# A change to a kernel

A Trainium2 kernel in Tile. Each change is traced through the code before it is run; then its result is given, and at the end why.

## The inputs

From the reference program:

~~~python
D_MODEL = 1024
BATCH = 1
SEQ = 2048
DEPTH = 2
DEC_BATCH = 1
DEC_SEQ = 64
PAST_LEN = 256
CHUNK = 64
HEAD_DIM = 64
N_HEADS_A = 16
N_KV_A = 2
WINDOW_A = 128
PAST_CHUNKS_A = WINDOW_A // CHUNK
N_HEADS_B = 16
PAST_CHUNKS_B = 8
REL_CLIP_B = 128
T5_BUCKETS = 32
T5_MAX_DIST = 128
WIDTH_A = N_HEADS_A * HEAD_DIM
WIDTH_B = N_HEADS_B * HEAD_DIM
IN_A = 2 * WIDTH_A + 2 * N_KV_A * HEAD_DIM
IN_B = 2 * WIDTH_B + 2 * N_HEADS_B * HEAD_DIM
EPS = 1e-6
NEG_INF = -1e30
kernel_name = 'hybrid_streaming_swa_sink_chunkband_step'
_drawn_inputs = setup_inputs
def setup_inputs(seed: int = 0) -> dict:
    key = jax.random.key(seed)
    ks = jax.random.split(key, 20)
    f32 = jnp.float32
    la = min(WINDOW_A, PAST_LEN)
    lb = min(PAST_CHUNKS_B * CHUNK, PAST_LEN)
    nrm = lambda k, shape, s=1.0: (jax.random.normal(k, shape, f32) * s).astype(f32)
    return {
        'x_prompt': nrm(ks[0], (BATCH, SEQ, D_MODEL)),
        'x_sample': nrm(ks[1], (DEC_BATCH, DEC_SEQ, D_MODEL)),
        'cache_k_a': nrm(ks[2], (DEC_BATCH, la, N_KV_A, HEAD_DIM)),
        'cache_v_a': nrm(ks[3], (DEC_BATCH, la, N_KV_A, HEAD_DIM)),
        'cache_k_b': nrm(ks[4], (DEC_BATCH, lb, N_HEADS_B, HEAD_DIM)),
        'cache_v_b': nrm(ks[5], (DEC_BATCH, lb, N_HEADS_B, HEAD_DIM)),
        't5_table': nrm(ks[6], (T5_BUCKETS, N_HEADS_A), 0.3),
        'norm_a': 1.0 + nrm(ks[7], (D_MODEL,), 0.02),
        'w_in_a': nrm(ks[8], (D_MODEL, IN_A), D_MODEL ** -0.5),
        'q_norm_a': 1.0 + nrm(ks[9], (HEAD_DIM,), 0.02),
        'k_norm_a': 1.0 + nrm(ks[10], (HEAD_DIM,), 0.02),
        'sinks_a': nrm(ks[11], (N_HEADS_A,), 0.5),
        'w_out_a': nrm(ks[12], (WIDTH_A, D_MODEL), WIDTH_A ** -0.5),
        'norm_b': 1.0 + nrm(ks[13], (D_MODEL,), 0.02),
        'w_in_b': nrm(ks[14], (D_MODEL, IN_B), D_MODEL ** -0.5),
        'q_norm_b': 1.0 + nrm(ks[15], (HEAD_DIM,), 0.02),
        'k_norm_b': 1.0 + nrm(ks[16], (HEAD_DIM,), 0.02),
        'rel_bias_b': nrm(ks[17], (N_HEADS_B, 2 * REL_CLIP_B + 1), 0.3),
        'w_out_b': nrm(ks[18], (WIDTH_B, D_MODEL), WIDTH_B ** -0.5),
    }
def setup_inputs(seed=0):
    import zlib
    import numpy as np
    out = dict(_drawn_inputs(seed))
    spreads = {}
    factors = {'t5_table': 2.804,
     'norm_a': 2.834,
     'q_norm_a': 8.0,
     'sinks_a': 64.0,
     'norm_b': 2.726,
     'q_norm_b': 8.0,
     'rel_bias_b': 4.377}
    for name, (base, spread) in spreads.items():
        noise = np.random.default_rng([zlib.crc32(name.encode()), seed]).standard_normal(out[name].shape)
        drawn = base * np.exp(spread * noise) if base else spread * noise
        out[name] = __import__('jax').numpy.asarray(drawn.astype(out[name].dtype))
    for name, factor in factors.items():
        out[name] = (out[name] * factor).astype(out[name].dtype)
    return out
~~~

## The kernel

This version passes the check below. Parts that the changes do not touch are left out, as marked.

~~~python
import math
from contextlib import ExitStack
import concourse.bass as bass
import concourse.tile as tile
from concourse import mybir
from concourse.masks import make_identity
from concourse._compat import with_exitstack
F32 = mybir.dt.float32
F32R = mybir.dt.float32r
F16 = mybir.dt.float16
I32 = mybir.dt.int32
AF = mybir.ActivationFunctionType
ALU = mybir.AluOpType
AX = mybir.AxisListType
P = 128
D = 1024
KC = 8
SEQ = 2048
TS = 64
TOK = SEQ + TS
UT = 256
NU = SEQ // UT
NT = SEQ // P
NO = 8
OT = TOK // NO
HD = 64
CA = 128
CB = 256
EPS = 1e-6
BIG = 1e30
VL = 383
WB = 3
XB = 4
XN = 7
EARLY = 3
MORE = 4.7
WN = 12
AVG_A = 5.02
AL, AP_ = 0.7, 4
BL, BP_ = 1.8, 4
FR = 0.6
KEEP = [1, 1] + [0] * (NU - 1)
PACE_B = 2.45
PACE_S = 2.9
QY = 1
NS = 4
HB, WB_, PB, VB = 2.0 ** 10, 2.0 ** 14, 2.0 ** 14, 16.0
LAG = 4
HALF = 5 * 2 * P
TURNED = (0,)
# ... lines 51 to 83 left out
):
    nc = tc.nc
    cp = ctx.enter_context(tc.tile_pool(name="cp", bufs=1))
    sb = ctx.enter_context(tc.tile_pool(name="sb", bufs=2))
    pp = ctx.enter_context(tc.tile_pool(name="pp", bufs=2, space=bass.MemoryType.PSUM))
    dr = ctx.enter_context(tc.tile_pool(name="dr", bufs=1, space=bass.MemoryType.DRAM))
    uid = [0]
    def const(shape, name, dt=F32):
        return cp.tile(shape, dt, tag=name, name=name)
    def t(tag, shape, bufs=2, dt=F32):
        uid[0] += 1
        return sb.tile(shape, dt, tag=tag, name=f"{tag}_{uid[0]}", bufs=bufs)
    def psum(tag, cols, bufs, pool=None):
        uid[0] += 1
        return (pool or pp).tile([P, cols], F32, tag=tag, name=f"{tag}_{uid[0]}", bufs=bufs)
# ... lines 99 to 124 left out
    held = {}
    def times(dst, a, c):
        nc.vector.tensor_scalar(dst, a, c, 1.0, op0=ALU.mult, op1=ALU.mult)
    def exponent(dst, a):
        nc.vector.tensor_scalar(
            dst.bitcast(I32), a.bitcast(I32), 0x7F800000, None, op0=ALU.bitwise_and
        )
# ... lines 132 to 168 left out
    S_W, C_B, G_B, H_B = (lambda h, i=i: scl[:, h, i : i + 1] for i in range(4))
    S_WO, S_OG, C_O = (scl[:, 8, i : i + 1] for i in range(3))
    row = const([P, 64], "scrow")[0:1]
    scanned, pending = [], []
    def scan_source(i):
        if i < 64:
            return w_in_b[i // 8, i % 8 // 2, :, i % 2, :]
        if i < 80:
            return w_o_b[(i - 64) // 8, i % 8 // 2, :, i % 2, :]
        return cv_b[2 * (i - 80) : 2 * (i - 80) + 2].rearrange("e p c h d -> p e (c h d)")
    def scan(i=None):
        if pending:
            j, raw = pending.pop()
            nc.vector.tensor_reduce(
                most[:, j : j + 1], raw, axis=AX.X, op=ALU.max, apply_absolute_value=True
            )
            scanned.append(j)
        if i is not None:
            raw = t("scan", [P, 512], 2)
            dst = raw if i < 80 else raw.rearrange("p (e c) -> p e c", e=2)
            behind(load(dst, scan_source(i)).ins, held["last"])
            pending.append((i, raw))
    def largest(j, a, b):
        assert set(range(a, b)) <= set(scanned)
        nc.vector.tensor_reduce(
            top[:, j : j + 1], most[:, a:b], axis=AX.X, op=ALU.max, apply_absolute_value=True
        )
    def across(a, b):
        ps = psum("tp", 512, 1)
        for j in range(a, b):
            nc.tensor.transpose(ps[0:1, (j - a) * P : (j - a + 1) * P], top[:, j : j + 1], ident)
        nc.vector.tensor_reduce(
            row[:, a:b], ps[0:1, 0 : (b - a) * P].rearrange("p (j q) -> p j q", j=b - a),
            axis=AX.X, op=ALU.max,
        )
        nc.vector.tensor_scalar(row[:, a:b], row[:, a:b], 1e-12, 1.0, op0=ALU.max, op1=ALU.mult)
    def powers(m, e, r):
        nc.vector.tensor_scalar(
            e.bitcast(I32), m.bitcast(I32), 0x7F800000, None, op0=ALU.bitwise_and
        )
        nc.vector.reciprocal(r, e)
    def everywhere(h, o):
        w = o.shape[1]
        ps = psum("tp", 512, 1)
        nc.tensor.matmul(ps[:, :w], ones[0:1, 0:1].to_broadcast([1, P]), o, start=True, stop=True)
        nc.vector.tensor_copy(scl[:, h, :w], ps[:, :w])
        if 0 < h < 8 and len(TURNED) == 1:
            r = scl[halves[TURNED[0]], h, 2:3]
            times(r, r, PB)
    def input_top(h):
        mv = most[:, 8 * h : 8 * h + 8]
        nc.vector.tensor_tensor(mv, mv, gain[:, 1, :], op=ALU.mult)
        largest(h, 8 * h, 8 * h + 8)
    def input_across(h):
        across(h, h + 1)
        e, r, o = row[:, 16:17], row[:, 17:18], row[:, 20:24]
        powers(row[:, h : h + 1], e, r)
        times(o[:, 0:1], r, WB_)
        times(o[:, 1:2], e, 1 / (HB * WB_))
        times(o[:, 2:3], o[:, 1:2], 0.5 / VB if h > 0 and len(TURNED) == 2 else 0.5 / (VB * PB))
        nc.vector.tensor_tensor(o[:, 2:3], o[:, 2:3], e, op=ALU.mult)
        times(o[:, 3:4], o[:, 1:2], 0.5)
    def input_scales(h):
        everywhere(h, row[:, 20:24])
        nc.vector.tensor_scalar(gsb[:, h], gain[:, 1, :], S_W(h), 1.0, op0=ALU.mult, op1=ALU.mult)
    def output_top():
        largest(8, 64, 80)
        largest(9, 80, 84)
# ... lines 237 to 252 left out
    def output_scales():
        everywhere(8, row[:, 32:35])
    def scale_work(hp, u, e):
        at = 2 * u + e
# ... lines 257 to 275 left out
    vec = dr.tile([2, 16, VL], F32, tag="vec", name="vec")
    skew = dr.tile([2, 16, P, VL], F32, tag="skew", name="skew")
    def behind(x, anchor):
        tc.add_manual_dep(
            x, anchor.name,
            mybir.DependencyInfo(mybir.DependencyClass.NoSync, mybir.DependencyReason.DATA),
            reason="order",
        )
    def bias_vectors_a():
        oh = held["oh"]
        ps = psum("tp", 512, 1)
        nc.tensor.matmul(ps[:16, :VL], tab[:32, :16], oh[:32, :VL], start=True, stop=True)
        held["va"] = va = t("row", [P, VL], 2)
        times(va[:16, :VL], ps[:16, :VL], nup[:16, 0:1])
    def bias_vectors_b():
        held["vb"] = vb = t("res", [P, 2 * OT], 2)
        vr = t("res", [P, 2 * OT], 2)
        load(vr[:16, :257], rel_rev)
        nc.vector.memset(vb[:16, 0:127], 0.0)
        nc.vector.tensor_scalar(
            vb[:16, 127:383], vr[:16, 0:256], vr[:16, 0:1], 1.0, op0=ALU.subtract, op1=ALU.mult
        )
        times(vb[:16, 127:383], vb[:16, 127:383], nup[:16, 1:2])
    def keep(layer):
        store(vec[layer], held[("va", "vb")[layer]][:16, :VL])
    def spread(layer, q):
        for h in range(4 * q, 4 * q + 4):
            row = t("row", [P, VL], 2)
            ld = load(row, vec[layer, h].partition_broadcast(P))
            st = store(skew[layer, h], row)
            if layer or q:
                behind(ld.ins, held["last"])
                behind(st.ins, held["last"])
    BT = const([P, 3 * 640], "BT")
# ... lines 310 to 338 left out
    def copy_caches(i):
        dst, src, n = (
            (ka_s, ck_a_rows[0], 64), (va_s, ck_a_rows[1], 64),
            (kb_s, ck_b_rows[0], 192), (vb_s, ck_b_rows[1], 192),
        )[i]
        behind(store(dst[0:n, :], src[64 : 64 + n, :]).ins, held["last"])
# ... lines 345 to 347 left out
    og = [dr.tile([P, KC, TOK], F32, tag=n, name=n) for n in ("oga", "ogb")]
    x1 = dr.tile([P, KC, TOK], F32, tag="x1", name="x1")
    xs = [dr.tile([P, 2 * KC * TOK], dt, tag=n, name=n) for n, dt in (("xsa", F32), ("xsb", F16))]
    def wide(x):
        return x if x.dtype == F16 else x.bitcast(F32)
    class Item:
        pass
    class Background:
        def __init__(self):
            self.queue, self.anchors, self.cost, self.lazy = [], {}, 0.0, False
        def put(self, cost, fn, urgent=False, lazy=False, weights=False):
            it = Item()
            it.fn, it.cost, it.urgent, it.weights = fn, cost, urgent, weights
            if urgent:
                self.queue.insert(sum(q.urgent for q in self.queue), it)
            else:
                self.queue.append(it)
            self.cost += cost
            if not (self.lazy or lazy):
                self.run(it)
            return it
        def anchor(self, *instructions):
            for r in instructions:
                self.anchors[r.ins.engine] = r.ins
        def run(self, it):
            if it.fn is None:
                return
            fn, it.fn = it.fn, None
            self.queue.remove(it)
            self.cost -= it.cost
            traced = nc.cur_bb.bb.instructions
            start = len(traced)
            fn()
            for x in traced[start:]:
                a = self.anchors.get(x.engine)
                if a is not None and self.lazy:
                    tc.add_manual_dep(
                        x, a.name,
                        mybir.DependencyInfo(mybir.DependencyClass.NoSync, mybir.DependencyReason.DATA),
                        reason="background",
                    )
        def drain(self, budget, most=KC):
            for it in list(self.queue):
                if budget <= 0:
                    break
                if it.fn is None or it.weights and most == 0:
                    continue
                most -= it.weights
                budget -= it.cost
                self.run(it)
        def share(self, least, parts, few):
            left = sum(it.weights for it in self.queue)
            self.drain(max(least, self.cost / parts), 1 if left <= few else 2)
    bg = Background()
    halves = [slice(0, 64), slice(64, 128)]
    def load_weights(g, *specs, scale=None):
        dt = F32R if scale is None else F16
        chunks, raws = [], []
        for src, C in specs:
            J = 512 // C
# ... lines 408 to 451 left out
        ws, todo = [], []
# ... lines 453 to 459 left out
        def emit(m=len(chunks)):
            while len(raws) < min(WB + spare, len(chunks)):
                fetch()
            for _ in range(min(m, len(todo))):
                i, w = todo.pop(0)
                w.item = bg.put(0.66, split(i, w), lazy=filler.n > 0, weights=True)
        return ws, fetch, emit
    def weights_of(w, k):
        wt, j = w[k]
        bg.run(wt.item)
        return wt.h[:, j, :], wt.l[:, j, :]
    def parts_of(xx, T, joint):
        if joint:
            return xx[:, : 4 * T].rearrange("p (k s) -> p k s", k=2), None
        v = xx[:, : 4 * T].rearrange("p (e k s) -> p e k s", e=2, k=2)
        return v[:, 0], v[:, 1]
    def load_act(
        src, o, T, squares=False, joint=False, lead=None, cache=None, cached=False, dt=F32R,
        rows=None, scale=None,
# ... lines 479 to 482 left out
        def kept(c):
            return cache[:, o * 2 * KC + 4 * c * T : o * 2 * KC + 4 * (c + 1) * T]
        def place(c):
            if dt == F32R:
                return t("xx", [P, 4 * OT], XN, dt)
            if c % 2 == 0:
                x.pair = t("xx", [P, 8 * OT], XN, dt)
            return x.pair[:, 4 * T * (c % 2) : 4 * T * (c % 2 + 1)]
# ... lines 491 to 504 left out
        def fetch():
            c = len(raws)
            if c < 4:
                raw = t("xraw", [P, 2 * OT], XB)
                rv = raw[:, : 2 * T].rearrange("p (k s) -> p k s", k=2)
                held["last"] = load(rv, src[:, 2 * c : 2 * c + 2, o : o + T]).ins
                raws.append(rv)
# ... lines 512 to 572 left out
    def halve(tt, w):
        nc.gpsimd.tensor_tensor(nhalf[:, tt : tt + w], rr[0][:, tt : tt + w], mhalf[:, :w], op=ALU.mult)
    def token_scales(unit, x, ps):
        for q, q2 in zip(x.items, x.squares):
            bg.run(q)
            bg.run(q2)
        part = x.sum[0]
        _, T, tiles = unit
        sums_to_scales(0, tiles[0][0], [part[:, i * P : (i + 1) * P] for i in range(len(tiles))], ps)
    def sums_to_scales(layer, tt, parts, ps):
        w = len(parts)
        for i, part in enumerate(parts):
            nc.tensor.matmul(ps[:, 2 * i : 2 * i + 2], part, ones, start=True, stop=True)
        v = t("ms", [P, 8])
        nc.vector.tensor_scalar(
# ... lines 588 to 597 left out
    def token_rows(unit):
        _, T, tiles = unit
        ps = psum("tp", 512, 1)
        for i, (tt, _, _) in enumerate(tiles):
            nc.tensor.matmul(
                ps[:, i * P : (i + 1) * P], rr[1][:, tt : tt + 1].to_broadcast([P, P]), ident,
                start=True, stop=True,
            )
        rows = t("rows", [P, UT], 1)
        nc.vector.tensor_scalar(rows[:, :T], ps[:, :T], HB, 1.0, op0=ALU.mult, op1=ALU.mult)
        return rows
    def row_scales(unit):
        _, T, tiles = unit
        w = len(tiles)
        tt = tiles[0][0]
        acc = t("ms", [P, 8])
        for i, (_, t0, n) in enumerate(tiles):
            r0 = (tt + i) * P
            for h in range(2):
# ... lines 617 to 629 left out
    def project(tile_, xc, w, C, res, ps=None):
        tt, t0, n = tile_
        ps = ps or psum("pj", 512, 2)
        for k in range(KC):
            wh, wl = weights_of(w, k)
# ... lines 635 to 649 left out
    def gate_of(ps, scale, g, one=1.0):
        W = g.shape[1]
        e = t("e", [P, 256], 1)[:, :W]
        held["evac"] = nc.scalar.activation(e, ps, AF.Tanh, scale=scale).ins
        nc.vector.scalar_tensor_tensor(g, e, one, ps, op0=ALU.add, op1=ALU.mult)
# ... lines 655 to 686 left out
    def evacuate_sample(hp, ps, g):
        a = t("pa", [P, 384], 4)
        lo, hi = halves
        pieces = [
            (a[lo, 0:128], 0), (a[hi, 0:128], 128), (a[lo, 256:384], 256),
            (g[lo, 0:HD], 384), (g[hi, 0:HD], 384 + HD),
        ]
        sc = C_B(hp)
        low = t("res", [P, 2 * OT], 2)[lo, 0:512]
        nc.scalar.activation(low, ps[hi], AF.Identity, scale=sc[hi])
        def sums():
            for d, c in pieces:
                w = d.shape[1]
                nc.vector.scalar_tensor_tensor(
                    d, ps[lo, c : c + w], sc[lo], low[:, c : c + w], op0=ALU.mult, op1=ALU.add
                )
            split_v(TS, a[lo, 256:384], VS[:, 2])
        return a, bg.put(1.6, sums, True)
    def head_norm(n, src, spread=True):
        H = src.shape[1] // HD
# ... lines 707 to 726 left out
        def scale():
            fv = f[0][:n, :H]
            sv = src.rearrange("p (h d) -> p h d", d=HD)
            nc.vector.tensor_tensor(sv, sv, fv.unsqueeze(2).to_broadcast([n, H, HD]), op=ALU.mult)
        return [bg.put(0.15 * H, squares, True), bg.put(0.1 * H, scale, True)]
    def gate(n, g):
        def fn():
            W = g.shape[1]
            e = t("sq", [P, 256], 2)
            nc.scalar.activation(e[:n, :W], g, AF.Tanh, scale=0.5)
            nc.vector.scalar_tensor_tensor(g, e[:n, :W], 1.0, g, op0=ALU.add, op1=ALU.mult)
        return [bg.put(0.3, fn)]
    def split_v(n, src, vt):
        sv = src.rearrange("p (h d) -> p h d", d=HD)
        nc.scalar.copy(vt[:n, :, 0:HD], sv)
        nc.gpsimd.tensor_tensor(vt[:n, :, HD:P], sv, vt[:n, :, 0:HD].bitcast(F32), op=ALU.subtract)
    def store_kv(layer, rows, kn, v, kdst, vdst):
        def fn():
            ko = t("ko", [P, 2 * HD], 1)
            nc.gpsimd.tensor_tensor(ko[rows], kn, kgr[rows, layer, :], op=ALU.mult)
            if layer:
                held["later"].append(lambda: (store(kdst, ko[rows]), store(vdst, v)))
            else:
                store(kdst, ko[rows])
                store(vdst, v)
        return bg.put(0.1, fn)
    KA = const([P, SEQ], "KA", F16)
    KB = const([P, SEQ], "KB", F16)
    VT = t("values", [P, NT, 2, P], 1, F32R)
    KSA = const([P, CB + TS], "KSA", F32R)
    KSB = const([P, CB + TS], "KSB", F32R)
    VS = const([P, 3, 2, P], "VS", F32R)
    def split_to(dst_hi, dst_lo, src, scale=None):
        if scale is None:
            a = nc.scalar.copy(dst_hi, src)
            b = nc.vector.tensor_tensor(dst_lo, src, wide(dst_hi), op=ALU.subtract)
        else:
            a = nc.scalar.activation(dst_hi, src, AF.Identity, scale=scale)
            b = nc.vector.scalar_tensor_tensor(
                dst_lo, src, scale, wide(dst_hi), op0=ALU.mult, op1=ALU.subtract
            )
        return a, b
    def split_at(x, c):
        return x[:, :c], x[:, c:]
# ... lines 771 to 786 left out
    def transpose(out, in_):
        n = in_.shape[0]
        nc.tensor.transpose(out, in_, ident[:n, :n])
    QS = const([P, 4, P], "QS", F32R)
    Q2 = [const([P, 512], f"q2_{i}", F16) for i in range(2)]
    turn = [0]
    def zero(x):
        nc.gpsimd.memset(x.bitcast(F32), 0.0)
# ... lines 795 to 798 left out
    def low_queries():
        turn[0] += 1
        return Q2[turn[0] % 2]
    class Filler:
        def __init__(self):
            self.jobs, self.n, self.gen, self.done, self.total = [], -1, None, 0.0, 0.0
            self.attending = False
        def add(self, prefetch, weights, gen, early=True):
            j = Item()
            j.prefetch, j.weights, j.gen, j.early = prefetch, weights, gen, early
            self.jobs.append(j)
        def step(self):
            if self.gen is None:
# ... lines 812 to 817 left out
                for q in self.x.items:
                    bg.run(q)
                if self.n + 1 < len(self.jobs):
                    nxt = self.jobs[self.n + 1]
# ... lines 822 to 834 left out
            if not self.attending:
                bg.drain(FR * c)
            return True
        def to(self, mark):
            while self.done < mark - 0.01 and self.step():
                pass
    filler = Filler()
    finished = {}
    def layer_a():
# ... lines 844 to 846 left out
        def add_unit(qd, place, unit):
            u, T, tiles = unit
            mine = []
            for tl in tiles:
                it = Item()
                it.qd, it.unit, it.tile, it.ready, it.todo = qd, unit, tl, False, []
                mine.append(it)
            items.extend(mine)
# ... lines 855 to 867 left out
            def weights(*m):
                if qd not in st.emit:
                    (st.w[qd],), _, st.emit[qd] = load_weights(0, (w_qg_a[qd], 512))
                st.emit[qd](*m)
                if qd == 0:
                    for q in st.x[0, 0].squares:
                        bg.run(q)
            def take_kv(it, ps):
                tt, t0, n = it.tile
                last = u == NU
                it.kv = pr = evacuate(0, tt, n, ps, 256, 0)
                kn, v = pr[:n, 0:128], pr[:n, 128:256]
                split_v(n, v, VS[:, 1] if last else VT[:, tt])
                it.knorm = head_norm(n, kn, False)
                if last:
                    it.knorm.append(store_kv(0, slice(0, n), kn, v, ka_s[64:128, :], va_s[64:128, :]))
                elif tt == NT - 1:
                    it.knorm.append(store_kv(0, slice(0, n), kn, v, ka_p, va_p))
            def take_qg(it, ps):
                tt, t0, n = it.tile
                it.pr, it.gate = evacuate(0, tt, n, ps, 512, 256)
                it.todo += head_norm(n, it.pr[:n, 0:256], qd > 0)
                if n < P:
                    it.todo += gate(n, it.gate[:n])
                it.ready = True
            def both(gens):
                left, c = list(gens), [0.0] * len(gens)
                while left:
                    for g in list(left):
                        try:
                            yield next(g)
                        except StopIteration as e:
                            c[left.index(g)] = e.value
                            left.remove(g)
                return c
            def first():
                xc = st.x.pop((qd, u))
                pk = [psum("o", 512, 1), psum_a("sa", 512, 4)]
                kvs, qgs = [[], []], [[], []]
                yield from both([project(it.tile, xc, st.wkv, 256, o, ps) for it, o, ps in zip(mine, kvs, pk)])
                bias_vectors_a()
                keep(0)
                yield 2 * 3 * 256 / 2400
                for i, c in enumerate(both([project(it.tile, xc, st.w[qd], 512, o) for it, o in zip(mine, qgs)])):
                    if i == 7:
                        token_scales(unit, xc, psum("tp", 512, 1))
                        for it, o in zip(mine, kvs):
                            take_kv(it, o[0])
# ... lines 916 to 921 left out
            def gen():
# ... lines 923 to 930 left out
                for it in mine:
                    if qd == 0 and not heads_up:
                        out = []
                        c = yield from project(it.tile, xc, st.wkv, 256, out)
                        if u == 1 and it is mine[0]:
                            token_scales(unit, xc, psum("o", 512, 1))
                        take_kv(it, out[0])
                        if u == 1:
# ... lines 939 to 962 left out
        for qd in range(4):
            for place, unit in enumerate(order[2:5] + order[:2] + order[5:] if qd == 1 else order):
                add_unit(qd, place, unit)
        def keys(it):
            for q in it.knorm:
                bg.run(q)
            tt, t0, n = it.tile
            tp = psum_a("sa", 512, 4)[:, :n]
            transpose(tp, it.kv[:n, 0:128])
            gk = (kf, ksc)[it.unit[0] == NU][:, 0:1]
            if it.unit[0] == NU:
                kd = [a[:, CA : CA + TS] for a in (KSA, KSB)]
            else:
                kd = [a[:, tt * P : (tt + 1) * P] for a in (KA, KB)]
            for kk, rows in zip(kd, halves):
                nc.scalar.activation(kk[0:64], tp[rows], AF.Identity, scale=gk[rows])
            for kk, rows in zip(kd, halves):
                nc.vector.scalar_tensor_tensor(
                    kk[64:128], tp[rows], gk[rows], wide(kk[0:64]),
                    op0=ALU.mult, op1=ALU.subtract,
                )
        def turned(it, done):
            tp = psum("tp", 512, 1)
            if it is not None:
                for q in it.todo:
                    bg.run(q)
                for j in range(2):
                    n = it.tile[2]
                    transpose(tp[:, j * n : (j + 1) * n], it.pr[:n, j * P : (j + 1) * P])
            if done is not None:
                for j in range(2):
                    m = done.tile[2]
                    transpose(tp[:, 256 + j * m : 256 + (j + 1) * m], done.G[:m, j * P : (j + 1) * P])
            if it is not None:
                queries(it, tp[:, : 2 * n])
            if done is not None:
                done.gt = gate_t(tp[:, 256 : 256 + 2 * m].rearrange("p (j s) -> p j s", j=2), m)
            if it is not None:
                lows(it)
        def queries(it, tp):
            n = it.tile[2]
            if it.unit[0] == NU:
# ... lines 1005 to 1010 left out
            d2 = [q2.rearrange("p (j e) s -> p j e s", e=2)[0:64, :, hh, :n] for hh in range(2)]
            src = [tp[r].rearrange("p (j s) -> p j s", j=2) for r in halves]
            for hh, rows in enumerate(halves):
                nc.scalar.activation(d1[hh][rows], src[hh], AF.Identity, scale=gq[rows, 0:1])
            it.todo = []
            it.low = d1, d2, src, gq
        def lows(it):
            d1, d2, src, gq = it.low
            for hh, rows in enumerate(halves):
                nc.vector.scalar_tensor_tensor(
                    d2[hh], src[hh], gq[rows, 0:1], wide(d1[hh][rows]),
                    op0=ALU.mult, op1=ALU.subtract,
                )
            for hh, rows in enumerate(halves):
                if it in items[-3:]:
                    nc.scalar.activation(d1[hh][halves[1 - hh]], src[hh], AF.Identity, scale=gq[rows, 0:1])
                else:
                    load(wide(d1[hh][halves[1 - hh]]), wide(d1[hh][rows]))
        def scores(it):
            for q in it.todo:
                bg.run(q)
            qd = it.qd
            u = it.unit[0]
# ... lines 1034 to 1040 left out
            K = (KA, KB)[kv]
            if u == NU:
                K = (KSA, KSB)[kv]
# ... lines 1044 to 1053 left out
            for h in range(4):
                if h % 2 == 0:
                    S = psum_a("sa", 512, 4)
                    Sv += [S[:, 0:256], S[:, 256:512]]
                nc.tensor.matmul(Sv[h][:n, :nk], it.q1[:, h, :n], keys_, start=True, stop=False)
                nc.tensor.matmul(Sv[h][:n, :nk], it.q2[:, h, :n], keys_, start=False, stop=True)
            it.nm = nm = t("nm", [P, 4], 3)
            it.sm = sm = t("sm", [P, 4], 3)
# ... lines 1062 to 1091 left out
        def values(it):
# ... lines 1093 to 1097 left out
            for c, (vt, kn) in enumerate(it.vts):
                PT = psum_a("sa", 512, 4)
# ... lines 1100 to 1105 left out
        def outputs(it):
# ... lines 1107 to 1109 left out
            O = psum("o", 512, 1)
            m = len(it.vts)
            for c, (vt, kn) in enumerate(it.vts):
                nc.tensor.matmul(O[:, : 4 * n], vt, hi[c], start=c == 0, stop=False)
                nc.tensor.matmul(O[:, : 4 * n], vt, lo[c], start=False, stop=c == m - 1)
# ... lines 1115 to 1122 left out
        def pipeline():
            N = len(items)
            for i in range(-3, N + 1):
# ... lines 1126 to 1130 left out
                if 0 <= i < N:
                    scores(items[i])
                    if i == N - 1:
                        held["scored"] = True
                    bg.share(AL, AP_, 3)
                filler.to(c0 + 0.3 * (end - c0))
# ... lines 1137 to 1150 left out
    def gate_t(GT, n, scale=0.5):
        J = GT.shape[1]
        gt = t("gt", [P, 256], 1)
        gtv = gt[:, : J * n].rearrange("p (j s) -> p j s", j=J)
        nc.scalar.activation(gtv, GT, AF.Identity, scale=scale)
        return gtv
    held["later"] = []
    def finish_pairs(Ov, gtv, n, dst, later=False):
        J = gtv.shape[1]
        o1 = t("o1", [P, 256])
        o1v = o1[:, : J * n].rearrange("p (j s) -> p j s", j=J)
        for hh, rows in enumerate(halves):
            nc.scalar.copy(o1v[rows], Ov[64:128, :, hh, :])
        for hh, rows in enumerate(halves):
            nc.vector.tensor_tensor(o1v[rows], Ov[0:64, :, hh, :], o1v[rows], op=ALU.add)
        nc.gpsimd.tensor_tensor(o1v, gtv, o1v, op=ALU.mult)
# ... lines 1167 to 1170 left out
    def layer_b():
# ... lines 1172 to 1174 left out
        def add_unit(hp, unit):
# ... lines 1176 to 1181 left out
            def prefetch():
                for j in range(NO):
                    assert finished["x1", j] == 2 or j * OT >= u * UT + T
                rows = None if hp else token_rows(unit)
                st.x[hp, u] = x = load_act(
                    x1, u * UT, T, False, T == TS, None, xs[1], hp > 0, F16, rows
                )
                return x
            def weights(*m):
                if hp not in st.emit:
                    (st.w[hp],), _, st.emit[hp] = load_weights(1, (w_in_b[hp], 512), scale=gsb[:, hp])
                st.emit[hp](*m)
            def gen():
                xc = st.x.pop((hp, u))
                it.prs, it.todo = [], []
                it.gate = t("pb", [P, 2, P], 5)
                if "VH" not in held:
# ... lines 1199 to 1202 left out
                    held["turn"] = 0
                for e, (tt, t0, n) in enumerate(tiles):
                    out = []
                    c = yield from project((tt, t0, n), xc, st.w[hp], 512, out)
                    if last:
                        pr, sums = evacuate_sample(hp, out[0], it.gate[:, e])
                        it.prs.append(pr)
                        v, kn = pr[:n, 256:384], pr[n:, 0:128]
                        it.todo += [sums] + head_norm(P, pr[:, 0:128]) + gate(P, it.gate[:, e, 0:HD])
                        it.todo.append(
                            store_kv(1, slice(n, P), kn, v, kb_s[192:256, cols], vb_s[192:256, cols])
                        )
                        it.ready = True
                        yield c
                        continue
                    pr = evacuate_b(hp, tt, out[0], it.gate[:, e])
                    it.prs.append(pr)
                    v, kn = pr[:n, 256:384], pr[:n, 128:256]
                    it.todo += head_norm(n, pr[:n, 0:256])
                    if it is its[0] and e == 0:
                        block_scales(TOK - OT)
                    if tt >= NT - 4:
                        o = (tt - (NT - 4)) * P
                        it.todo.append(
                            store_kv(1, slice(0, P), kn, v, kb_p[o : o + P, cols], vb_p[o : o + P, cols])
                        )
# ... lines 1229 to 1234 left out
        for hp in range(8):
            for unit in order:
                add_unit(hp, unit)
        def queries(it):
            for q in it.todo:
                bg.run(q)
            u, T, tiles = it.unit
            sample = u == NU
            gk, gq = ((kf, qf), (ksc, qsc))[sample]
            gk, gq = gk[:, 1:2], gq[:, 1:2]
            if u == 1:
                load_cache(ckt_b[it.hp], cv_b[it.hp], CB, True)
            tp = psum("tp", 512, 1)
            if u == NU:
                transpose(tp[:, 0:P], it.prs[0][:, 0:P])
                kd = [a[:, CB : CB + TS] for a in (KSA, KSB)]
                q1, q2 = ([QS[:, 2 * e + hh, hh * T : hh * T + T] for hh in range(2)] for e in range(2))
            else:
                for pr, (tt, t0, n) in zip(it.prs, tiles):
                    for j in range(2):
                        transpose(tp[:, j * T + t0 : j * T + t0 + n], pr[:n, j * P : (j + 1) * P])
                it.q1 = t("q1", [P, 2, UT], 2, F16)
                it.q2 = low_queries().rearrange("p (h s) -> p h s", h=2)
                kd = [a[:, u * UT : (u + 1) * UT] for a in (KA, KB)]
                q1, q2 = ([q[:, hh] for hh in range(2)] for q in (it.q1, it.q2))
            qt = [tp[r, 0:T] for r in halves]
            kt = [tp[r, T : 2 * T] for r in halves]
            for hh, rows in enumerate(halves):
                nc.scalar.activation(q1[hh][rows], qt[hh], AF.Identity, scale=gq[rows])
                nc.scalar.activation(kd[hh][rows], kt[hh], AF.Identity, scale=gk[rows])
            def copies():
                for hh, rows in enumerate(halves):
                    load(wide(q1[hh][halves[1 - hh]]), wide(q1[hh][rows]))
            if it not in its[-2:]:
                held["later"].append(copies)
            def low(hh, rows):
                def fn():
                    nc.vector.scalar_tensor_tensor(
                        q2[hh][rows], qt[hh], gq[rows], wide(q1[hh][rows]),
                        op0=ALU.mult, op1=ALU.subtract,
                    )
                    nc.vector.scalar_tensor_tensor(
                        kd[hh][halves[1 - hh]], kt[hh], gk[rows], wide(kd[hh][rows]),
                        op0=ALU.mult, op1=ALU.subtract,
                    )
                    if it in its[-2:]:
                        nc.scalar.activation(
                            q1[hh][halves[1 - hh]], qt[hh], AF.Identity, scale=gq[rows]
                        )
                return fn
            it.todo = [bg.put(1.0, low(hh, rows), True) for hh, rows in enumerate(halves)]
        def scores(it, i, h):
            u, T, tiles = it.unit
            hp = it.hp
            if hp not in st.bias:
                st.bias[hp] = [bias_tile(1, 2 * hp + e) for e in range(2)]
            tt, t0, n = tiles[i]
            if i == 0 and h == 0:
                for q in it.todo:
                    bg.run(q)
                it.sm = t("sm", [P, 4], 3)
                it.nm = t("nm", [P, 4], 3)
                it.p, it.ph, it.pl = {}, {}, {}
                it.base = 0 if u == NU else max(tt - 4, 0)
            S = psum_b("sb", 1024, 2)
            it.p[i, h] = p = t("p", [P, 640], 3)
            if u == NU:
                n, nk, o, w = P, CB + TS, 0, 1
                nc.gpsimd.memset(p[:, nk : 3 * P], 0.0)
                for e in range(4):
                    nc.tensor.matmul(
                        S[:, :nk], QS[:, 2 * (e % 2) + e // 2], (KSA, KSB)[e // 2], start=e == 0, stop=e == 3
                    )
                soft = [(r, st.bias[hp][e][r, b0 : b0 + nk], 0) for e, (r, b0) in enumerate(zip(halves, (256, 320)))]
            else:
                kt0 = max(tt - 4, 0)
                K, k0, nk, w = (KA, KB)[h], kt0 * P, (tt - kt0 + 1) * P, 4
                near, b0 = max(nk - 256, 0), 640 - nk
                o = 512 - near
                for c0, c1 in ((0, near), (near, nk)):
                    if c0 == c1:
                        continue
                    kk = K[:, k0 + c0 : k0 + c1]
                    dst = S[:n, o + c0 : o + c1]
                    nc.tensor.matmul(dst, it.q1[:, h, t0 : t0 + n], kk, start=True, stop=False)
                    nc.tensor.matmul(dst, it.q2[:, h, t0 : t0 + n], kk, start=False, stop=True)
                soft = [(slice(0, n), st.bias[hp][h][:, b0 : b0 + nk], 2 * i + h)]
            for r, b, c in soft:
                mi = nc.vector.tensor_tensor_reduce(
                    out=p[r, :nk], in0=S[r, o : o + nk], in1=b,
                    op0=ALU.add, op1=ALU.min, scale=down[r, 1:2], scalar=3e38, accum_out=it.nm[r, c : c + 1],
                )
            if turned(it, h):
                nc.vector.tensor_scalar(
                    it.nm[:, c : c + 1], it.nm[:, c : c + 1], math.log(PB), 1.0,
                    op0=ALU.add, op1=ALU.mult,
# ... lines 1331 to 1353 left out
        def turned(it, h):
            return it.unit[0] != NU and it.hp > 0 and h in TURNED
        def parts(it, i, h, p, m):
            held["turn"] = r = (held["turn"] + 1) % 3
            it.two = it.two if i else {}
            it.two[i] = two = held["two"][:, 5 * r : 5 * r + m]
            pv = p.rearrange("p (c q) -> p c q", q=P)[:, :m]
            hi = nc.scalar.copy(two[:, :, 0, :], pv)
            lo = nc.gpsimd.tensor_tensor(two[:, :, 1, :], pv, two[:, :, 0, :], op=ALU.subtract)
            bg.anchor(hi, lo)
            it.two[i] = two.rearrange("p c l q -> p (c l q)")
        def turn_p(it, i, h, two):
            if i == 0:
                it.ph[h] = t("pt", [P, 2 * HALF], 2, F16)
            m = two.shape[1]
            nc.sync.dma_start_transpose(
                it.ph[h][:, HALF * i : HALF * i + m].rearrange("p (c q) -> p c q", q=P), two
            )
        def values(it, i, h, short):
# ... lines 1373 to 1383 left out
            PT = psum_b("sb", 1024, 2)
# ... lines 1385 to 1395 left out
        def then(it, i, h):
            late = it.hp > 0 and len(TURNED)
            if it.unit[0] == NU:
                return [
# ... lines 1400 to 1403 left out
            if turned(it, h):
                two = it.two[i]
                todo = [(1, "call", lambda: turn_p(it, i, h, two))]
                return todo + [(LAG, "call", lambda: turned_products(it, h))] * last
            return [(1, "values", (it, i, h))] + [(2 + late, "products", (it, h))] * last
        def sample_outputs(it):
            O = psum("o", 512, 1)
            for c in range(3):
                vs = VS[:, c].rearrange("p h d -> p (h d)")
                nc.tensor.matmul(O[:, 0:256], it.ph[0][:, c, 0:P], vs, start=c == 0, stop=False)
                nc.tensor.matmul(O[:, 0:256], it.pl[0][:, c, 0:P], vs, start=False, stop=c == 2)
            it.o = o = t("o1", [P, 256])[:, 0:HD]
            for hh, r in enumerate(halves):
                nc.scalar.copy(o[r], O[r, hh * P : hh * P + HD])
            for hh, r in enumerate(halves):
                nc.vector.tensor_tensor(o[r], O[r, hh * P + HD : (hh + 1) * P], o[r], op=ALU.add)
            nc.gpsimd.tensor_tensor(o, it.G[:, 0:HD], o, op=ALU.mult)
        def sample_turned(it):
            tp = psum("o", 512, 1)
            transpose(tp[0:HD, 0:P], it.o)
            o = t("o1", [P, 256])[:, 0:TS]
            for hh, r in enumerate(halves):
                nc.scalar.activation(o[r], tp[0:HD, hh * TS : (hh + 1) * TS], AF.Identity, scale=0.5)
            store(og[1][:, it.hp, SEQ:TOK], o)
            finished[1, NU] = finished.get((1, NU), 0) + 1
        def turned_products(it, h):
            u, T, tiles = it.unit
            ta, tb = tiles[0][0], tiles[1][0]
            ka, kb = max(ta - 4, 0), max(tb - 4, 0)
            if h == 0:
                it.O = psum("o", 512, 1)
            def moving(kt, low):
                if kt > ta:
                    return it.ph[h][:, HALF + 2 * P * (kt - kb) + P * low :][:, :P], P, UT
                c = it.ph[h][:, 2 * P * (kt - ka) + P * low :][:, :P]
                if kt < kb:
                    return c, 0, P
                return (
                    bass.AP(
                        tensor=c.tensor, offset=c.offset,
                        ap=[c.ap[0], [HALF - 2 * P * (kb - ka), 2], c.ap[-1]],
                    ),
                    0, UT,
                )
            for kt in [kb] + [k for k in range(ka, tb + 1) if k != kb]:
                for low in range(2):
                    x, q0, q1_ = moving(kt, low)
                    nc.tensor.matmul(
                        it.O[:, h * T + q0 : h * T + q1_], held["VH"][:, kt, h], x,
                        start=kt == kb and not low, stop=kt == tb and low == 1,
                    )
            if h == 1:
                gates(it)
                finish(it)
        def gates(it):
            u, T, tiles = it.unit
            n = tiles[0][2]
            GT = psum_b("sb", 1024, 2) if it.hp and len(TURNED) else psum("tp", 512, 1)
            for e, (_, t0, _) in enumerate(tiles):
                transpose(GT[:, t0 : t0 + n], it.G[:n, e * P : (e + 1) * P])
            it.gt = gate_t(GT[:, :T].rearrange("p (j s) -> p j s", j=1), T, G_B(it.hp))
        def finish(it):
            u, T, tiles = it.unit
            finish_pairs(
                it.O[:, : 2 * T].rearrange("p (j e s) -> p j e s", j=1, e=2),
                it.gt,
                T,
                og[1][:, it.hp : it.hp + 1, u * UT : u * UT + T],
                True,
            )
            finished[1, u] = finished.get((1, u), 0) + 1
        def products(it, h):
            u, T, tiles = it.unit
            ta, tb = tiles[0][0], tiles[1][0]
            VH = held["VH"]
            full = [(VH[:, kt, h], kt - it.base, 0, UT) for kt in range(max(tb - 4, 0), ta + 1)]
            short = [(VH[:, ta - 4, h], ta - 4 - it.base, 0, P)] if ta >= 4 else []
            short.append((VH[:, tb, h], (tb - it.base) % 5, P, UT))
            last = len(full) - 1
            def product(x, low, start=False, stop=False):
                vt, c, q0, q1_ = x
                p = (it.ph, it.pl)[low][h]
                nc.tensor.matmul(it.O[:, h * T + q0 : h * T + q1_], vt, p[:, c, q0:q1_], start=start, stop=stop)
            def begin():
                if h == 0:
                    it.O = psum("o", 512, 1)
                product(full[0], 0, start=True)
                product(short[0], 0)
            def rest():
                if h == 1:
                    gates(it)
                for y, x in enumerate(full):
                    if y:
                        product(x, 0)
                    product(x, 1, stop=y == last)
                if h == 1:
                    finish(it)
            between = [begin]
            for x in short:
                between += [lambda x=x, low=low: product(x, low) for low in range(2) if (x, low) != (short[0], 0)]
            return between, rest
        def flush():
            later, held["later"] = held["later"], []
            for fn in later:
                fn()
        def pipeline():
            filler.attending = False
            bg.lazy = True
            for q in Q2:
                zero(q[0:64, 256:512])
# ... lines 1514 to 1517 left out
            filler.to(its[1].mark)
            filler.attending = True
            todo, step = [], 0
            def due(at):
                flush()
                now = [x for x in todo if x[0] <= at]
                todo[:] = [x for x in todo if x[0] > at]
                short, rests, vals = [], [], []
                for _, kind, x in now:
# ... lines 1527 to 1535 left out
                for fn in short + rests:
                    fn()
            for x, it in enumerate(its):
                sample = it.unit[0] == NU
                heads = [(0, 0)] if sample else [(i, h) for h in range(2) for i in range(2)]
# ... lines 1541 to 1547 left out
                def goal(s):
                    filler.to(c0 + min((end - c0) * s / (2 * len(heads)), (near - c0) * s / NS))
                for y, (i, h) in enumerate(heads):
                    scores(it, i, h)
                    bg.share(BL, BP_, KC)
                    goal(2 * y + 1)
                    due(step)
                    todo += [(step + d, kind, o) for d, kind, o in then(it, i, h)]
                    step += 1
                    if sample and x + 1 < len(its):
# ... lines 1558 to 1564 left out
                assert x + 2 >= len(its) or its[x + 2].ready
            while todo:
                filler.to(filler.done + 2.6)
                due(step)
# ... lines 1569 to 1572 left out
    def sums(a, b):
        if "sums" not in held:
            held["sums"] = t("row", [P, VL], 2)
        assert b <= 6 * P or "scored" in held
        if b <= cut:
            c = (a + 4 * P) % cut
            return BT[:, c : c + b - a]
        return held["sums"][:, a - cut : b - cut]
    def sum_squares(first, o, rv):
        s2 = t("p", [P, 640], 3)[:, : 2 * OT].rearrange("p (k s) -> p k s", k=2)
        nc.scalar.activation(s2, rv, AF.Square)
        ends = sorted({o, o + OT} | {x for x in (cut - 4 * P, cut) if o < x < o + OT})
        for a, b in zip(ends, ends[1:]):
            dst, x = sums(a, b), s2[:, :, a - o : b - o]
            nc.vector.tensor_tensor(dst, x[:, 0] if first else dst, x[:, 1], op=ALU.add)
            if not first:
                nc.vector.tensor_tensor(dst, dst, x[:, 0], op=ALU.add)
    def block_scales(o):
        tiles = [tt for tt in range(NT) if o < (tt + 1) * P <= o + OT]
        if o + OT == TOK:
            nc.vector.tensor_copy(sums(TOK, TOK + TS), sums(SEQ, TOK))
            tiles.append(NT)
        sums_to_scales(1, tiles[0], [sums(tt * P, (tt + 1) * P) for tt in tiles], psum("o", 512, 1))
    def output_jobs(layer, half, xin, xout):
        st = Item()
        st.x, st.emit, st.res = {}, None, None
        def residual(j, c):
            rv = t("res", [P, 2 * OT], 2).rearrange("p (k s) -> p k s", k=2)
            load(rv, xin[:, c : c + 2, j * OT : (j + 1) * OT])
            return rv
        def weights(*m):
            if st.emit is None:
                (st.w,), _, st.emit = load_weights(
                    None, ((w_o_a, w_o_b)[layer][half], 512), scale=(None, S_WO)[layer]
                )
            st.emit(*m)
        def add_unit(j):
            o = j * OT
            def prefetch():
                for u, T, tiles in units:
                    if u * UT < o + OT and u * UT + T > o:
                        assert finished[layer, u] == (4 * len(tiles), 8)[layer]
                st.x[j] = x = load_act(og[layer], o, OT, dt=(F32R, F16)[layer], scale=(None, S_OG)[layer])
                if half == 0 and j == 0:
                    st.res = residual(0, 0)
                return x
            def gen():
                oc = st.x.pop(j)
                w = st.w
                for m in range(4):
                    if m % 2 == 0:
                        c = 4 * half + m
                        rv, st.res = st.res or residual(j, c), None
                    ps = psum("pj", 512, 2)
                    for k in range(KC):
                        oh, ol = (a[:, k % 2, :] for a in oc.parts[k // 2])
# ... lines 1629 to 1660 left out
    with tc.manual_schedule(engines={mybir.EngineType.PE}):
# ... lines 1662 to 1667 left out
        with tc.tile_pool(name="pa", bufs=4, space=bass.MemoryType.PSUM) as scores_pool[0]:
            attend_a()
        with tc.tile_pool(name="pb", bufs=2, space=bass.MemoryType.PSUM) as scores_pool[0]:
# ... lines 1671 to 1673 left out
_OUTS = [
# ... lines 1675 to 1684 left out
def _t5_onehot():
    import numpy as np
    rel = np.arange(VL) - 255
    n = np.abs(rel)
    lim = [12, 16, 23, 32, 46, 64, 91]
    large = 8 + np.sum(n[:, None] >= np.array(lim)[None, :], axis=1)
    b = np.where(rel > 0, 16, 0) + np.where(n < 8, n, large)
    oh = np.zeros((32, VL), np.float32)
    oh[b, np.arange(VL)] = 1.0
    return oh
def kernel(**inputs):
# ... lines 1696 to 1701 left out
    def kblocks(w):
        n = w.shape[1]
        return w.reshape(4, 2, P, n).transpose(0, 2, 1, 3)
# ... lines 1705 to 1759 left out
    for name, arr in ins.items():
        arr = np.ascontiguousarray(arr)
        arrays[f"in_{name}_dram"] = arr
        args.append(
            nc.dram_tensor(f"in_{name}_dram", arr.shape, _mybir.dt.from_np(arr.dtype), kind="ExternalInput").ap()
        )
    for i, shape in enumerate(_OUTS):
        args.append(nc.dram_tensor(f"out_{i}_dram", shape, _mybir.dt.float32, kind="ExternalOutput").ap())
    with _tile.TileContext(nc, schedule_with_timeline_sim=True) as tc:
        hybrid_encoder_kernel(tc, *args)
    r = _run(nc, [arrays], core_ids=[0])
# ... lines 1771 to 1776 left out
~~~

## The check

Each version is built for the chip and then run in the instruction-level simulator with its race detector on. The run must end, and the outputs must be finite and agree with the reference within bounds. A version can fail by a data race, a semaphore race, a deadlock, NaN or inf, wrong values, a read of memory that it has not written, or a refusal by the build. The simulator fills memory that was never written with NaN and refuses most reads of bytes that still belong to an earlier tile. Tile gives a tile its slot at its first write; tiles of one tag take their slots in the order in which the code first writes them, while other ready work may be reordered; a deadlock over slots is found when the kernel is built.

## Change 1, to the kernel above

~~~diff
--- before.py
+++ after.py
@@ -1282,7 +1282,7 @@
                             q1[hh][halves[1 - hh]], qt[hh], AF.Identity, scale=gq[rows]
                         )
                 return fn
-            it.todo = [bg.put(1.0, low(hh, rows), True) for hh, rows in enumerate(halves)]
+            held["lows"] = it.todo = [bg.put(1.0, low(hh, rows), True) for hh, rows in enumerate(halves)]
         def scores(it, i, h):
             u, T, tiles = it.unit
             hp = it.hp
@@ -1458,7 +1458,9 @@
         def gates(it):
             u, T, tiles = it.unit
             n = tiles[0][2]
-            GT = psum_b("sb", 1024, 2) if it.hp and len(TURNED) else psum("tp", 512, 1)
+            for q in held["lows"]:
+                bg.run(q)
+            GT = psum("tp", 512, 1)
             for e, (_, t0, _) in enumerate(tiles):
                 transpose(GT[:, t0 : t0 + n], it.G[:n, e * P : (e + 1) * P])
             it.gt = gate_t(GT[:, :T].rearrange("p (j s) -> p j s", j=1), T, G_B(it.hp))
~~~

### Trace

1. Hunk one: `queries` in layer B now also stores its list of two `bg.put(1.0, low(hh, rows), True)` items as `held["lows"]`; no memory is touched. Hunk two: `gates` first runs each item of `held["lows"]`, then takes `GT` from tag "tp" (512 columns, one bank, bufs 1) for every pair. Before, pairs with `it.hp` > 0 used tag "sb" (1024 columns, two banks, 2 slots). The transposes and `gate_t` stay.

2. Size: T is 256 in every non-sample unit, so `GT[:, :T]` covers 1 KiB of a 2 KiB bank. The operands `it.G[:n, e * P : (e + 1) * P]` and `ident` are unchanged. PE writes PSUM and ScalarE reads it in `gate_t`, both legal by the Trainium skill's PSUM page. Pair 0 already took this shape from "tp".

3. PSUM space: "pj" 2 banks, "tp" 1, "o" 1, "sb" 2 × 2 = 4, together 8 of 8 for layer B. No tag is added, so the total stands.

4. Is `held["lows"]` set before the first `gates`? `gates` comes from `products(it, 1)` or `turned_products` at h == 1. With `TURNED = (0,)`, h = 1 goes by `products`, queued by `then(it, i, h)` after `scores(it, ...)`. Those scores read `it.q1`, made in `queries(it)`, which assigns the key. The name therefore exists.

5. Why the lows matter: `qt` and `kt` are slices of the "tp" tile of `queries`, and `low` reads them on VectorE later. If `GT` took the only "tp" slot while these reads were still untraced, PE, under `manual_schedule`, would stop at a transpose needing a release by instructions further on.

6. When can that happen? For hp > 0, `then` gives `2 + late` with `late` = 1, so the last head, at step s, has its products due at s + 3. The next unit's four heads are steps s + 1 to s + 4, so `gates` comes at its third head. Where the following unit's `queries` is called lies in left-out pipeline lines, so its lows may be pending. The new loop runs them before `psum("tp", ...)`, and every read of `qt` and `kt` is in `fn` or in the ScalarE activations traced by `queries` itself. For the last two units the extra `nc.scalar.activation` is also inside `fn`. The hazard is closed by `bg.run(q)`.

7. Can an older unit's lows be missed, as only the newest list is held? `scores` at i == 0, h == 0 runs all of `it.todo`, the same list, before that unit's later work. A second `queries` with the first's lows pending would itself need the "tp" slot. The newest list suffices.

8. Can an item run twice? `run` returns on `it.fn is None`, and sets it to None before calling. Later `for q in it.todo: bg.run(q)` does nothing. `gates` is called from `due`, not inside `drain`, and `drain` iterates a copy.

9. Does running lows earlier overwrite live data? `q2` alternates between two `Q2` tiles by `turn`; with unit x in its third head and the lows of x + 1, the write goes to the tile of x − 1 where neither neighbour is the sample, and its scores were all traced. For KA and KB, `queries` already overwrote `kd[hh][rows]` of the same block, so a later score needing old keys would already be spoiled. In the sample, `QS` is likewise written by `queries` first. Tile orders these accesses by tile history.

10. Could PE and VectorE wait in a circle? GT's transposes wait for the lows; the lows wait for the transposes and activations of `queries`, all traced earlier. Their background anchors are earlier instructions too. `it.O` is already open, but the lows do not touch tag "o". No edge points forward.

11. Other "tp" users in layer B: `across`, `everywhere` and `token_rows` write and read the tile within one call. `gate_t` reads GT at once, so the slot frees without waiting on `finish`. Whole callers in `scale_work` are partly left out, but the printed helpers leave no read behind.

12. Fewer "sb" tiles only change which slot S and PT receive; each is written by its own matmuls before being read, with slot waits by Tile.

13. Weighing: the riskiest new access is the GT transpose into the single "tp" bank while `qt` and `kt` may be unread. The loop over `held["lows"]` just before the allocation closes it. No fault remains in the printed lines; the forecast is a pass, with left-out pipeline lines as the residual doubt.

Verdict before the run: it passes the check (chance of passing: 88 in 100).

### Result

The version passed the check.

## Why change 1 passed

A near version deadlocked:

~~~text
DeadlockException: Deadlock detected!
Tile wl_3625_18294 (needed by I-18295, InstDMACopy from kernel.py::422) is waiting for a slot of tag 'wl' of pool 'sb' (bufs=12); all of that tag's slots are held by wl_3271_16421, wl_3272_16423, wl_3273_16425, wl_3283_16484, wl_3288_16506, wl_3299_16547, wl_3304_16571, wl_3350_16803, wl_3608_18209, wl_3609_18211, wl_3610_18213, wl_3620_18272.
Tile xx_3232_16204 (needed by I-16205, InstDMACopy from kernel.py::494) is waiting for a slot of tag 'xx' of pool 'sb' (bufs=7); all of that tag's slots are held by xx_3120_15611, xx_3121_15613, xx_3159_15823, xx_3160_15825, xx_3196_16013, xx_3197_16015, xx_3231_16202.
[cut]
~~~

From that version to this one:

~~~diff
--- before.py
+++ after.py
@@ -1283,5 +1283,5 @@
                         )
                 return fn
-            it.todo = [bg.put(1.0, low(hh, rows), True) for hh, rows in enumerate(halves)]
+            held["lows"] = it.todo = [bg.put(1.0, low(hh, rows), True) for hh, rows in enumerate(halves)]
         def scores(it, i, h):
             u, T, tiles = it.unit
@@ -1459,4 +1459,6 @@
             u, T, tiles = it.unit
             n = tiles[0][2]
+            for q in held["lows"]:
+                bg.run(q)
             GT = psum("tp", 512, 1)
             for e, (_, t0, _) in enumerate(tiles):
~~~

The break would come in `gates`, at `GT = psum("tp", 512, 1)`. Tag "tp" has one slot, and `queries` leaves reads of its own "tp" tile to later: `low` reads `qt` and `kt` inside items put with `bg.put(1.0, low(hh, rows), True)`. If `GT` is taken while those items are untraced, the transposes into `GT` wait for a slot whose last readers come later in the code. PE runs under `tc.manual_schedule`, so its later work stands behind those transposes. The circle closes if the deferred reads need that later work: `run` ties a late-traced item to its engine's newest anchor, which may belong to a later head. The VectorE anchor calls are not in the printed lines, so this last link is inferred.

`for q in held["lows"]: bg.run(q)`, placed before the allocation, traces every remaining read of that tile first; its release then depends only on earlier instructions.

The near version takes `GT` from "tp" without that loop and deadlocks. Its printed lines name tiles of 'wl' and 'xx' waiting for slots of 'sb', with all 12 and all 7 held. These tiles hold weights and activations for the projections, which is likely the backlog behind a stopped PE; no printed line names 'tp', and the rest of the message is cut. The two versions differ only in the stored list and the loop, so the loop is what removes the deadlock. The rule is from the code and the check's slot rule: where PE runs under `tc.manual_schedule` and the deferred reads may need PE's later work, a one-slot tile's readers must be traced before the next tile's first write.

On a chip. No chip run of this version is shown, and a pass in the simulator leaves that open.

The trace in hindsight. Steps 5 and 6 decided it: they name the deferred `qt` and `kt` reads, the single "tp" slot and the loop that closes them. The near version's deadlock confirms that the hazard was real. The count in step 6 holds where the next unit is not the sample: `2 + late` is 3 for an untransposed head, which lands `gates` at the next unit's third head. Step 6 is too broad in giving every next unit four heads: the sample has one, by `heads = [(0, 0)] if sample`, so after a unit followed by the sample `gates` comes past the sample's head. The loop runs before `GT` there as well, so the verdict is not affected. Steps 6, 7 and 11 leaned on left-out lines: where `pipeline` calls `queries`, and parts of `scale_work`. The pass settles for the build that no other "tp" holder blocks `GT`, and that the older lists need no run here.

To carry over. When a tile is moved to a one-slot PSUM tag, list the deferred closures that still read that tag's previous tile, and check that each is traced before the new tile's first write.
